# mLSTM and gated convolution block with output projection and RMSNorm

A Trainium2 kernel in raw Bass, and a series of changes to it. Each change is traced through the code, then its result is given.

The kernel normalises the tokens, stores them transposed as fp16 high and low halves in xTh and xTl, and projects them for four heads, each over four prompt blocks of 512 tokens plus 80 mixed meta and sample tokens. For every head and block, pe_block computes nine projection tiles into the two PB banks and interleaves the attention, state and gate products through T0, T1, A, S and N. The scalar and vector engines empty these banks and split the results into fp16 pairs, which the GPSIMD queue stores in y_mid and a last phase reads back, multiplies by the output weights, adds to the input and normalises. Explicit semaphores whose values are computed from the head, block and tile order the engines, and the Order class chains dependent operations within one engine.

## The inputs

The reference program's inputs, by name, type and shape:

~~~text
x_prompt: float32 [1, 2048, 1024]
x_sample: float32 [8, 8, 1024]
state_conv: float32 [8, 2, 512]
state_mlstm_c: float32 [8, 4, 128, 128]
state_mlstm_n: float32 [8, 4, 128]
state_mlstm_m: float32 [8, 4]
meta_tokens: float32 [16, 1024]
norm_gain: float32 [1024]
w_in: float32 [1024, 4616]
conv_w: float32 [3, 512]
b_igate: float32 [4]
b_fgate: float32 [4]
mh_norm_gain: float32 [512]
w_out: float32 [1024, 1024]
final_norm_gain: float32 [1024]
~~~

## The kernel

This version passes the check below. Parts that the changes do not touch are left out, as marked.

~~~python
import concourse.bass as bass
from concourse import mybir
from contextlib import ExitStack
F32 = mybir.dt.float32
F16 = mybir.dt.float16
BF16 = mybir.dt.bfloat16
ALU = mybir.AluOpType
ACT = mybir.ActivationFunctionType
P = 128
D = 1024
KT = D // P
SEQ = 2048
META = 16
DB, DS = 8, 8
MIX = META + DB * DS
H = 4
CW = 512
NB, CH = 4, 4
BT = CH * P
NTOK = MIX + SEQ
EPS = 1e-6
NEG = -1.0e30
WS = 64.0
SK = float(P) ** -0.5
K, V, Q, GC, HC, GB, ZC, O, ZM = range(9)
NT = 9
TILE_COL = {GB: 0, GC: CW, HC: 2 * CW, ZC: 3 * CW, Q: 4 * CW, K: 5 * CW, V: 6 * CW, O: 7 * CW, ZM: 8 * CW}
IG_COL, FG_COL = 9 * CW, 9 * CW + H
GR = 32 + H
A_COL = 40
DV1 = P + 1
STATES_IN = DB * H + DB * 2 * H
STATES_OUT = STATES_IN + 3 * H
PARAMS = KT + 4 * H
STAGES = 3
XBUF = 3
SEGS = [(0, META)] + [(META + DS * i, DS) for i in range(DB)]
SAMPLE_ROUNDS = [(0, 3), (3, 6), (6, 8)]
T0_PRO = 2 + 2 * CH
T1_PRO = 4
X_HALF = {HC: (3,), GB: (5,), ZC: (7,)}
X_END = {V: (0,), Q: (1,), GC: (2,), HC: (4,), GB: (6,)}
X_SQUARE = {K: 0, Q: 1, GC: 2, HC: 3}
SPLIT_AT_HALF = {Q: (4,), GC: (5,), HC: (6,), GB: (7,), ZC: (8,)}
DVE_TURN = 61
ACT_TURN = 37
def t0_uses(b, first):
    names = []
    for t in range(NT):
        names += [("mix", t)] if b == 0 else []
        names += {V: [] if first and b == 0 else ["hT"], Q: ["kT"], GC: ["vT"]}.get(t, [])
        names += [("x", r) for r in X_HALF.get(t, ()) + X_END.get(t, ())] if first else []
    return names
def t1_uses(b, first):
    names = []
    for t in range(NT):
        names += {K: ["mix cols"] if b == 0 else [], Q: ["cols"]}.get(t, []) if first else []
        names += {Q: ["args"], GC: ["kv"], HC: ["score"], GB: ["num"], O: ["hT"]}.get(t, []) if b == 0 else []
        names += [("state", t - V)] if b == 1 and t in (V, Q, GC) else []
        names += {ZC: ["gates"], ZM: ["next cols"] if b == NB - 2 else []}.get(t, []) if first else []
    return names
def ordinal(uses, before, g, b, name, first):
# ... lines 63 to 69 left out
    return (g - 1) * turn + (start + inside + uses(b, False).index(name))
def t0(g, b, name, first):
    return ordinal(t0_uses, T0_PRO, g, b, name, first)
def t1(g, b, name, first):
    return ordinal(t1_uses, T1_PRO, g, b, name, first)
def tok0(b):
    return MIX + BT * b
def nth(g, b):
    return g * NB + b
class Order:
    def __init__(self, eng, sem, per_turn):
        self.eng, self.sem, self.per_turn, self.n, self.base, self.last = eng, sem, per_turn, 0, 0, None
    def did(self, instruction):
        instruction.then_inc(self.sem, 1)
        self.n += 1
        self.last = (self.sem, self.base + self.n)
    def mark(self, instruction, sem, value):
        self.last = (sem, value)
    def settle(self):
        if self.last:
            self.eng.wait_ge(*self.last)
    def after(self, op):
        def run(*operands, **named):
            self.settle()
            return op(*operands, **named)
        return run
    def enter(self, g):
        self.settle()
        self.start, self.base, self.last = self.n, (g - 1) * self.per_turn, None
    def leave(self, turns):
        assert self.n - self.start == self.per_turn, (self.sem, self.n - self.start, self.per_turn)
        self.base, self.last = (turns - 1) * self.per_turn, None
def build(nc, x_prompt, x_sample, state_conv, state_c, state_n, state_m, meta, norm_gain, w_in, conv_w,
# ... lines 103 to 105 left out
    with ctx:
        ctx.enter_context(nc.allow_non_contiguous_dma(reason="small parameters and states"))
        def sb(name, shape, dt=F32):
            return ctx.enter_context(nc.sbuf_tensor(name, shape, dt))
        def sem(name):
            return ctx.enter_context(nc.semaphore(name))
        xTh, xTl = sb("xTh", [P, KT, NTOK], F16), sb("xTl", [P, KT, NTOK], F16)
        Wh, Wl = sb("Wh", [P, NT, KT, P], F16), sb("Wl", [P, NT, KT, P], F16)
        Wg = sb("Wg", [P, KT, P], F16)
        mparts = sb("mparts", [64 + H, NTOK], BF16)
        cols = sb("cols", [P, 1 + NB * CH, 5, H])
        decs = sb("decs", [P, DB, H])
        Woh, Wol = xTh[:, :, 0:D], xTl[:, :, 0:D]
        ybuf = [x[:, :, D + META:D + META + BT].rearrange("p k (s t) -> p k s t", s=2) for x in (xTh, xTl)]
        wst = [sb(f"wst{i}", [P, KT, P]) for i in range(STAGES)]
        result = [w[:, :, :].rearrange("p k c -> p (k c)") for w in wst[0:2]]
        wgst = sb("wgst", [P, KT, 2 * H])
        xs = [sb(f"xs{i}", [P, D]) for i in range(XBUF)]
        junk = sb("junk", [P, D], F16)
        xtmp = [sb(f"xtmp{i}", [P, BT]) for i in range(2)]
        fgain = sb("fgain", [P, D])
# ... lines 127 to 142 left out
        mst = sb("mst", [H, NB * CH + 2])
        sm0, smn = sb("sm0", [H, DB]), sb("smn", [H, DB])
        restart, remix, forget = sb("restart", [H, BT]), sb("remix", [H, MIX]), sb("forget", [H, DB * DS])
        arow, mpart = sb("arow", [H, BT]), sb("mpart", [H, BT], BF16)
        rl, drl = sb("rl", [H, DB]), sb("drl", [H, DB * H])
        selneg = sb("selneg", [64 + H, P], BF16)
        kf, vf, qf = sb("kf", [P, BT]), sb("vf", [P, BT]), sb("qf", [P, BT])
        v1 = sb("v1", [P, CH, DV1])
        dp = sb("dp", [P, BT])
        eh = sb("eh", [P, BT])
        kw = sb("kw", [P, BT])
        u, gcs, yc, zs = sb("u", [P, BT + 2]), sb("gcs", [P, BT]), sb("yc", [P, BT]), sb("zs", [P, BT])
        tz, to, G = sb("tz", [P, BT]), sb("to", [P, BT]), sb("G", [P, BT])
        bcum, mrow = gcs[0:H, :], yc[0:H, :]
        sel, cn = sb("sel", [P, CH, 5]), sb("cn", [P, DV1])
        den, rec, hss, hms, hrs, hf = (sb(n, [P, CH]) for n in ("den", "rec", "hss", "hms", "hrs", "hf"))
        yst = sb("yst", [P, 2, 2, BT], F16)
        rows = sb("rows", [P, MIX])
        rbm = sb("rbm", [64 + H, MIX])
        kfm, vfm, qfm, gcm, ycm, zsm, tzm, tom, Gm, ehm, ymm = (
            sb(n, [P, MIX]) for n in ("kfm", "vfm", "qfm", "gcm", "ycm", "zsm", "tzm", "tom", "Gm", "ehm", "ymm"))
        um = sb("um", [P, META + 2 + DB * (DS + 2)])
        dpm, kwm, hnm = sb("dpm", [MIX, MIX]), sb("kwm", [MIX, P]), sb("hnm", [MIX, P])
        v1m, v1x = sb("v1m", [MIX, DV1]), sb("v1x", [MIX, DB, DV1])
        qm = sb("qm", [P, DB * (MIX + DS)])
        cs = sb("cs", [P, DB, DV1])
        selm, dselm = sb("selm", [MIX, 2]), sb("dselm", [P, DB])
# ... lines 170 to 172 left out
        bank = [ctx.enter_context(nc.psum_tensor(f"bank{i}", [P, BT], F32)) for i in range(8)]
        PB, T0, T1, A, S, N = bank[0:2], bank[2], bank[3], bank[4], bank[5], bank[6:8]
        T1_END = t1(H, 0, "args", False) - t1_uses(0, False).index("args")
        OUT = [bank[0:2], bank[4:6]]
# ... lines 177 to 211 left out
        def samples(ap):
            return ap[:, META:MIX].rearrange("p (b t) -> p b t", t=DS)
        def wide(ap, n):
            return ap.unsqueeze(2).broadcast_to([ap.shape[0], ap.shape[1], n])
        def evacuations(g, b, t):
            j = NT * b + t
            return j % 2, g * (NT * NB // 2) + j // 2
        def x_bank(count):
            return N[1] if count < T0_PRO and count % 2 else T0
        def chunks(ap):
            return ap.rearrange("p (c t) -> p c t", c=CH)
        def load_w(queue, g, t):
            src = w_in[:, bass.ds(g * P + TILE_COL[t], P)].rearrange("(k p) c -> p k c", p=P)
            queue.dma_start(wst[t % STAGES][:, :, :], src).then_inc(w_in_s[t % STAGES], 16)
        def load_states(queue, g):
            src = state_c[:, bass.ds(g, 1), :, :].rearrange("b h d v -> d (b h) v")
            queue.dma_start(cs[:, :, 0:P], src).then_inc(cs_in, 16)
        def load_rows(queue, done, at, *parts):
            for src in parts:
                queue.dma_start(prow[at:at + src.shape[0], :], src).then_inc(done, 16)
                at += src.shape[0]
        block = ctx.enter_context(nc.Block())
        @block.sync
        def _(sp):
# ... lines 236 to 245 left out
            def t0_after_x(unit):
                if unit <= CH:
                    return 2 * unit + 2
                b, c = divmod(unit - 1 - CH, CH)
                return t0(0, b, ("x", 2 * c + 1), True) + 1
# ... lines 251 to 261 left out
            for t in range(STAGES, NT):
                sp.wait_ge(w_low, t - STAGES + 1)
                load_w(sp, 0, t)
                if t - STAGES in (1, 3):
# ... lines 266 to 268 left out
            for t in range(KT):
                if t < STAGES:
                    sp.wait_ge(w_low, NT * H - STAGES + t + 1)
                else:
                    sp.wait_ge(wo_low, t - STAGES + 1)
                sp.dma_start(wst[t % STAGES][:, :, :],
                             w_out[:, t * P:(t + 1) * P].rearrange("(k p) c -> p k c", p=P)).then_inc(w_in_s[t % STAGES], 16)
            def load_y(slot, tok, n):
                for k in range(KT):
                    sp.dma_start(ybuf[slot][:, k, :, 0:n], y_mid[k, :, :, bass.ds(tok, n)]).then_inc(y_in[slot], 16)
            sp.dma_start(fgain[:, :], final_gain.rearrange("(o d) -> o d", o=1).broadcast_to([P, D])).then_inc(fg_in, 16)
            sp.wait_ge(mx_out_c, 16 * H)
            sp.wait_ge(mx_out_m, 16 * H)
            sp.wait_ge(tile_done, NT * (NB * H - 1) + 1)
            load_y(0, META, DB * DS)
            sp.wait_ge(x_scaled, 17)
            sp.dma_start(xs[0][0:DB * DS, :], x_sample.rearrange("b t d -> (b t) d")).then_inc(r_in[0], 16)
            for j in range(NB):
                sp.wait_ge(y_out_c, (j + (NB * (H - 1) + 1)) * 16)
                sp.wait_ge(y_out_m, (j + (NB * (H - 1) + 1)) * 16)
                for c in range(CH):
                    if c % 2 == 0:
                        slot = 1 - c // 2
                        sp.wait_ge(b_full, j * (2 * CH) + (0 if slot else 2))
                        load_y(slot, j * BT + (MIX + c * P), 2 * P)
                    i = (1 + c) % 2
                    sp.wait_ge(b_out, j * CH + c)
                    sp.dma_start(xs[i][:, :], x_prompt[0, bass.ds(j * BT + c * P, P), :]).then_inc(r_in[i], 16)
        @block.gpsimd
        def _(pool):
            made = [0]
            def step(ins):
                ins.then_inc(pool_step, 1)
                made[0] += 1
                pool.wait_ge(pool_step, made[0])
# ... lines 304 to 311 left out
            def x_power(unit):
                n = MIX if unit == 0 else P
                pool.wait_ge(x_sq, unit + 1)
                pool.tensor_scalar(msx[0:n, unit:unit + 1], ssx[0:n, unit:unit + 1], 1.0 / D, EPS, ALU.mult, ALU.add).then_inc(x_ms, 1)
                pool.wait_ge(x_ms, unit + 1)
                pool.tensor_tensor(rsx[0:n, unit:unit + 1], msx[0:n, unit:unit + 1], halves[0:n, 0:1], ALU.pow).then_inc(x_rs, 1)
# ... lines 318 to 351 left out
            def store_y(g, b, part):
                done, out = ((yc_low, y_out_c), (ym_low, y_out_m))[part]
                pool.wait_ge(done, nth(g, b) + 1)
                dst = y_mid[bass.ds(g + H * part, 1), :, :, tok0(b):tok0(b) + BT].rearrange("k p s t -> p (k s) t")
                pool.dma_start(dst, yst[:, part, :, :]).then_inc(out, 16)
            def store_mixed(g, part):
                done, out = ((mx_yc_low, mx_out_c), (mx_ym_low, mx_out_m))[part]
                pool.wait_ge(done, g + 1)
                dst = y_mid[bass.ds(g + H * part, 1), :, :, 0:MIX].rearrange("k p s t -> p (k s) t")
                pool.dma_start(dst, ystm[:, part, :, :]).then_inc(out, 16)
# ... lines 362 to 393 left out
            def b_tile(tile, n, c, dst):
                pool.wait_ge(b_ms, tile + 1)
                pool.tensor_tensor(rsx[0:n, c:c + 1], msx[0:n, c:c + 1], halves[0:n, 0:1], ALU.pow).then_inc(b_rs, 1)
                pool.wait_ge(b_out, tile + 1)
                pool.dma_start(dst, result[c % 2][0:n, :]).then_inc(b_store[c % 2], 16)
# ... lines 399 to 417 left out
        def _(pe):
            mm = nc.tensor.matmul
            def split_product(out, wh, wl, k0, k1, tok, n):
                for k in range(k0, k1):
                    xh, xl = xTh[:, k, tok:tok + n], xTl[:, k, tok:tok + n]
                    mm(out, wh[:, k, :], xh, start=(k == 0), stop=False)
                    mm(out, wh[:, k, :], xl, start=False, stop=False)
                    last = mm(out, wl[:, k, :], xh, start=False, stop=(k == KT - 1))
                return last
            def use_t0(count):
                pe.wait_ge(t0_free, count)
            def use_t1(count):
                pe.wait_ge(t1_free, count)
            def x_round(unit, r, count):
                n = MIX if unit == 0 else P
                pe.wait_ge(x_scaled, unit + 1)
                bank_ = x_bank(count)
                if count < T0_PRO:
                    if count > 1:
                        pe.wait_ge(t0_free, count - 1)
                else:
                    use_t0(count)
                for k in range(4):
                    last = nc.tensor.transpose(bank_[:, k * n:k * n + n], xs[unit % XBUF][0:n, (4 * r + k) * P:(4 * r + k + 1) * P],
                                               ident[0:n, 0:n])
                last.then_inc(t0_full, 1)
            def gates(rounds, tok, n, count):
                pe.wait_ge(x_low, rounds)
                use_t1(count)
                for k in range(KT):
                    mm(T1[:, 0:n], Wg[:, k, :], xTh[:, k, tok:tok + n], start=(k == 0), stop=False)
                    last = mm(T1[:, 0:n], Wg[:, k, :], xTl[:, k, tok:tok + n], start=False, stop=(k == KT - 1))
                last.then_inc(t1_full, 1)
            def columns(units, n, count):
                pe.wait_ge(rows_const, 1)
# ... lines 453 to 456 left out
                for c in range(1 if n == MIX else CH):
                    nc.tensor.transpose(T1[0:min(n, P), c * 64:c * 64 + GR], trr[:, c * P:c * P + min(n, P)], ident[64:64 + GR, 64:64 + GR])
                mm(T1[:, 256:256 + DB * H], ones[0:H, :], drl[:, :], start=True, stop=True).then_inc(t1_full, 1)
            def transposed(src, count):
                use_t0(count)
                for c in range(CH):
                    last = nc.tensor.transpose(T0[:, c * P:(c + 1) * P], src[:, c * P:(c + 1) * P], ident[:, :])
                last.then_inc(t0_full, 1)
            def chunk(g, b, c, first):
                n = nth(g, b)
                out = N[c // 2][:, (c % 2) * DV1:(c % 2 + 1) * DV1]
                if c == 0:
                    pe.wait_ge(s_free, n * 3 + 1)
                    pe.wait_ge(q_scaled, n + 1)
                    pe.wait_ge(t0_free, t0(g, b, "vT", first) + 1)
                    if b == 0:
                        pe.wait_ge(cn_meta, g + 1)
                    else:
                        pe.wait_ge(s_free, n * 3)
                else:
                    pe.wait_ge(a_free if c % 2 else s_free, n * 3 + 2 + (c - 1) // 2)
                mm(out, dp[:, c * P:(c + 1) * P], v1[:, c, :], start=True, stop=False)
                last = mm(out, eh[:, c * P:(c + 1) * P], cn[:, :], start=False, stop=True)
                if c == CH - 1:
                    last.then_inc(n_full, 1)
                kv, full, free = ((S, s_full, s_free), (A, a_full, a_free))[1 - c % 2]
                pe.wait_ge(free, n * 3 + 1 + c // 2)
                mm(kv[:, 0:DV1], kw[:, c * P:(c + 1) * P], v1[:, c, :], start=True, stop=True).then_inc(full, 1)
            def at_half(g, b, t, first):
                n = nth(g, b)
# ... lines 487 to 491 left out
                if t == Q:
                    if first:
                        pe.wait_ge(const2, 1)
                        columns(b + 2, BT, t1(g, b, "cols", first))
                    bank_, left = evacuations(g, b, K)
                    pe.wait_ge(p_free[bank_], left + 1)
                    transposed(kf, t0(g, b, "kT", first))
                if t == GC:
                    bank_, left = evacuations(g, b, V)
                    pe.wait_ge(p_free[bank_], left + 1)
                    transposed(vf, t0(g, b, "vT", first))
                if t == ZC:
                    chunk(g, b, 0, first)
                if t == O:
                    chunk(g, b, 2, first)
                if first:
                    for r in X_HALF.get(t, ()):
                        x_round(1 + CH * (b + 1) + r // 2, r % 2, t0(g, b, ("x", r), first))
            def at_end(g, b, t, first):
# ... lines 511 to 514 left out
                if t == Q:
# ... lines 516 to 521 left out
                    pe.wait_ge(n_free, n)
                    mm(N[0][:, :], selneg[:, :], m, start=True, stop=True).then_inc(e_full, 1)
                if t == GC:
                    bank_, left = evacuations(g, b, Q)
                    pe.wait_ge(p_free[bank_], left + 1)
                    pe.wait_ge(s_free, n * 3)
                    for c in range(CH):
                        cc = slice(c * P, (c + 1) * P)
                        last = mm(S[:, cc], kf[:, cc], qf[:, cc], start=True, stop=True)
                    last.then_inc(s_full, 1)
                if t == ZC:
                    chunk(g, b, 1, first)
# ... lines 534 to 537 left out
                if b == 1 and t in (V, Q, GC):
                    i0, i1 = SAMPLE_ROUNDS[t - V]
                    pe.wait_ge(mx_v_wide, g + 1)
                    use_t1(t1(g, b, ("state", t - V), first))
                    mm(T1[:, 0:(i1 - i0) * DV1], kwm[:, :], v1x[:, i0:i1, :].rearrange("p b v -> p (b v)"),
                       start=True, stop=True).then_inc(t1_full, 1)
                if first and t == ZC:
                    gates(2 + 2 * CH * (b + 2), tok0(b + 1), BT, t1(g, b, "gates", first))
                if first and b == NB - 2 and t == ZM:
                    columns(b + 3, BT, t1(g, b, "next cols", first))
            def mixed_end(g, b, t, first):
                if t == Q:
                    use_t1(t1(g, b, "args", first))
                    mm(T1[0:MIX, 0:MIX], rows[0:GR, 0:MIX], rbm[0:GR, :], start=True, stop=False)
                    mm(T1[0:MIX, 0:MIX], identb[0:MIX, 0:MIX], mixmask[:, :], start=False, stop=True)
                    mm(T1[:, P:P + MIX], ones[64:64 + H, :], rbm[64:64 + H, :], start=True, stop=True).then_inc(t1_full, 1)
                if t == GC:
                    pe.wait_ge(t0_free, t0(g, b, ("mix", V), first) + 1)
                    use_t1(t1(g, b, "kv", first))
                    nc.tensor.transpose(T1[0:MIX, 0:P], kfm[:, :], ident[:, :])
                    nc.tensor.transpose(T1[0:MIX, P:2 * P], vfm[:, :], ident[:, :]).then_inc(t1_full, 1)
                if t == HC:
                    pe.wait_ge(t0_free, t0(g, b, ("mix", Q), first) + 1)
                    use_t1(t1(g, b, "score", first))
                    mm(T1[0:MIX, 0:MIX], kfm[:, :], qfm[:, :], start=True, stop=True).then_inc(t1_full, 1)
                if t == GB:
                    use_t1(t1(g, b, "num", first))
# ... lines 565 to 569 left out
                    for i in range(DB):
                        mm(o, qm[:, i * MIX:(i + 1) * MIX], cs[:, i, :], start=False, stop=(i == DB - 1))
                    mm(T1[:, 2 * P:2 * P + DV1], kwm[0:META, :], v1m[0:META, :], start=True, stop=True).then_inc(t1_full, 1)
                if t == O:
                    use_t1(t1(g, b, "hT", first))
                    nc.tensor.transpose(T1[:, 0:MIX], hnm[:, :], ident[0:MIX, 0:MIX]).then_inc(t1_full, 1)
            def pe_block(g, b, first):
                for t in range(NT):
                    if b == 0:
                        pe.wait_ge(w_low, g * NT + (t + 1))
                    if b == 0:
                        use_t0(t0(g, b, ("mix", t), first))
                        split_product(T0[:, 0:MIX], Wh[:, t, :, :], Wl[:, t, :, :], 0, KT, 0, MIX).then_inc(t0_full, 1)
                    bank_, left = evacuations(g, b, t)
                    pe.wait_ge(p_free[bank_], left)
                    out = PB[bank_][:, :]
                    split_product(out, Wh[:, t, :, :], Wl[:, t, :, :], 0, KT // 2, tok0(b), BT)
                    at_half(g, b, t, first)
                    split_product(out, Wh[:, t, :, :], Wl[:, t, :, :], KT // 2, KT, tok0(b), BT).then_inc(tile_done, 1)
                    at_end(g, b, t, first)
            pe.wait_ge(const, 1)
            pe.wait_ge(par_in, 16 * 3)
            some = slice(STATES_IN, STATES_IN + PARAMS)
            nc.tensor.transpose(T1[:, 0:PARAMS], prow[some, :], ident[some, some]).then_inc(t1_full, 1)
            for unit in range(1 + CH):
                x_round(unit, 0, 2 * unit)
# ... lines 596 to 600 left out
            use_t1(2)
            nc.tensor.transpose(T1[:, 0:STATES_IN], prow[0:STATES_IN, :], ident[0:STATES_IN, 0:STATES_IN]).then_inc(t1_full, 1)
            gates(2 + 2 * CH, MIX, BT, 3)
            for b in range(NB - 1):
# ... lines 605 to 611 left out
            transposed(eh, t0(H, 0, "hT", False) - t0_uses(0, False).index("hT"))
            def b_tile(tile, n, slot, i, at):
                for h in range(2):
                    if not isinstance(tile, int):
                        pe.wait_ge(b_free, tile * 2 + (h - 2))
                    o = OUT[i][h][0:n, :]
                    for k in range(KT):
                        yh, yl = ybuf[slot][:, k, 0, at:at + n], ybuf[slot][:, k, 1, at:at + n]
                        wh, wl = Woh[:, k, h * BT:(h + 1) * BT], Wol[:, k, h * BT:(h + 1) * BT]
                        mm(o, yh, wh, start=(k == 0), stop=False)
                        mm(o, yh, wl, start=False, stop=False)
                        last = mm(o, yl, wh, start=False, stop=(k == KT - 1))
                    last.then_inc(b_full, 1)
            pe.wait_ge(wo_low, KT)
            pe.wait_ge(y_in[0], 16 * KT)
            pe.wait_ge(p_free[0], H * NT * NB // 2)
            pe.wait_ge(p_free[1], H * NT * NB // 2)
            pe.wait_ge(a_free, 3 * NB * H)
            pe.wait_ge(s_free, 3 * NB * H)
            b_tile(0, DB * DS, 0, 0, 0)
            pe.wait_ge(finals, 1)
            use_t1(T1_END)
            nc.tensor.transpose(T1[0:STATES_OUT, 0:P], par[:, 0:STATES_OUT], ident[:, :]).then_inc(t1_full, 1)
            with pe.Fori(0, NB) as j:
                for c in range(CH):
                    if c == 0:
                        pe.wait_ge(y_in[1], (j + 1) * 16 * KT)
                    if c == 2:
                        pe.wait_ge(y_in[0], (j + 2) * 16 * KT)
                    b_tile(j * CH + (1 + c), P, 1 - c // 2, (1 + c) % 2, (c % 2) * P)
        @block.scalar
        def _(act):
            order = Order(act, act_step, ACT_TURN)
            did, mark, fn = order.did, order.mark, order.after(nc.scalar.activation)
            def x_square(unit):
                n, s = (MIX if unit == 0 else P), unit % XBUF
                loads = unit // XBUF + (2 if s == 0 else 1)
                act.wait_ge(x_in[s], 16 * loads)
                mark(fn(junk[0:n, :], xs[s][0:n, :], ACT.Square, accum_out=ssx[0:n, unit:unit + 1]).then_inc(x_sq, 1), x_sq, unit + 1)
            def x_scale(unit):
                n, s = (MIX if unit == 0 else P), unit % XBUF
                act.wait_ge(x_rs, unit + 1)
                mark(fn(xs[s][0:n, :], xs[s][0:n, :], ACT.Copy, scale=rsx[0:n, unit:unit + 1]).then_inc(x_scaled, 1), x_scaled, unit + 1)
            def x_high_part(unit, r, count):
                n, tok = (MIX, 0) if unit == 0 else (P, MIX + (unit - 1) * P)
                i = 2 * unit + r
                act.wait_ge(t0_free, count + 1)
                mark(fn(xTh[:, 4 * r:4 * r + 4, tok:tok + n], xtmp[i % 2][:, 0:4 * n].rearrange("p (k t) -> p k t", k=4),
                   ACT.Copy).then_inc(x_high, 1), x_high, i + 1)
            def gate_logits(unit, n, count):
                act.wait_ge(t1_full, count + 1)
                if unit:
                    act.wait_ge(rows_ready, unit)
                mark(fn(grow[:, 0:n], T1[0:GR, 0:n], ACT.Identity, bias=biasg[:, :], scale=1.0 / WS).then_inc(g_logits, 1), g_logits, unit + 1)
            def gate_logs(unit, n):
                act.wait_ge(g_abs, unit + 1)
                mark(fn(gt[:, 0:n], gt[:, 0:n], ACT.Exp).then_inc(g_exp, 1), g_exp, unit + 1)
                mark(fn(gt[:, 0:n], gt[:, 0:n], ACT.Ln, bias=1.0).then_inc(g_ln, 1), g_ln, unit + 1)
            def columns_part(first_chunk, chunks_, n, count):
                act.wait_ge(t1_full, count + 1)
                src = T1[0:n, 0:64 * chunks_].rearrange("p (c k r) -> p c k r", k=2, r=32)[:, :, :, 0:H]
                for kind in range(2):
# ... lines 674 to 679 left out
                if first_chunk:
# ... lines 681 to 683 left out
                    did(fn(cols[:, some, 4, :], T1[:, 256 + CH * H:256 + 2 * CH * H].rearrange("p (c h) -> p c h", h=H), ACT.Copy))
                mark(fn(out, T1[:, 256:256 + k * H].rearrange("p (c h) -> p c h", h=H), ACT.Exp).then_inc(t1_free, 1), t1_free, count + 1)
            def split_w(g, t):
                act.wait_ge(w_in_s[t % STAGES], g * (16 * NT // STAGES) + 16 * (t // STAGES + 1))
                mark(fn(Wh[:, t, :, :], wst[t % STAGES][:, :, :], ACT.Copy, scale=WS).then_inc(w_high, 1), w_high, g * NT + (t + 1))
            def copy(out, src, scale):
                return fn(out, src, ACT.Copy, scale=scale)
            def mixed_start(g, b, t, first):
                count = t0(g, b, ("mix", t), first)
                src = T0[:, 0:MIX]
                if t in (HC, GB):
                    return
                act.wait_ge(t0_full, count + 1)
                if t == K:
                    mark(copy(kfm[:, :], src, SK / WS).then_inc(t0_free, 1), t0_free, count + 1)
                if t == V:
                    mark(copy(vfm[:, :], src, 1 / WS).then_inc(t0_free, 1), t0_free, count + 1)
                if t == Q:
                    act.wait_ge(mx_q, g)
                    mark(copy(qfm[:, :], src, 1 / WS).then_inc(t0_free, 1), t0_free, count + 1)
                if t == GC:
                    act.wait_ge(mx_gc_used, g)
                    mark(copy(gcm[:, :], src, 1 / WS).then_inc(t0_free, 1), t0_free, count + 1)
                if t == ZC:
                    act.wait_ge(mx_g, g)
                    mark(fn(tzm[:, :], src, ACT.Tanh, scale=0.5 / WS).then_inc(mx_tanh_zc, 1), mx_tanh_zc, g + 1)
                if t == O:
                    mark(fn(tom[:, :], src, ACT.Tanh, scale=0.5 / WS).then_inc(t0_free, 1), t0_free, count + 1)
                if t == ZM:
                    mark(fn(tzm[:, :], src, ACT.Tanh, scale=0.5 / WS).then_inc(mx_tanh_zm, 1), mx_tanh_zm, g + 1)
            def heads_high(g, b, count):
                n = nth(g, b)
                act.wait_ge(t0_free, count + 1)
                act.wait_ge(y_out_m, (n - 1) * 16)
                mark(fn(yst[:, 1, 0, :], dp[:, :], ACT.Copy).then_inc(ym_high, 1), ym_high, n)
            def at_half(g, b, t, first):
                if first and b == 0:
                    for tile in SPLIT_AT_HALF.get(t, ()):
                        split_w(0, tile)
                if t == V and not (first and b == 0):
                    heads_high(g, b, t0(g, b, "hT", first))
                if t == GC:
                    act.wait_ge(t0_full, t0(g, b, "vT", first) + 1)
                    mark(fn(v1[:, :, 0:P], chunks(T0[:, :]), ACT.Copy).then_inc(t0_free, 1), t0_free, t0(g, b, "vT", first) + 1)
                if t == GC and b == 0:
                    act.wait_ge(t1_full, t1(g, b, "args", first) + 1)
                    did(fn(dpm[:, :], T1[0:MIX, 0:MIX], ACT.Exp))
                    mark(fn(ehm[:, :], T1[:, P:P + MIX], ACT.Exp).then_inc(t1_free, 1), t1_free, t1(g, b, "args", first) + 1)
                if first:
                    for r in X_HALF.get(t, ()):
# ... lines 734 to 740 left out
            def evacuate(g, b, t):
# ... lines 742 to 744 left out
                if t in (HC, GB):
                    return
                act.wait_ge(tile_done, n * NT + (t + 1))
                if t == K:
                    mark(copy(kf[:, :], src, SK / WS).then_inc(free, 1), free, left + 1)
                if t == V:
                    mark(copy(vf[:, :], src, 1 / WS).then_inc(free, 1), free, left + 1)
                if t == Q:
                    act.wait_ge(q_scaled, n)
                    mark(copy(qf[:, :], src, 1 / WS).then_inc(free, 1), free, left + 1)
                if t == GC:
                    act.wait_ge(gc_used, n)
                    mark(copy(gcs[:, :], src, 1 / WS).then_inc(free, 1), free, left + 1)
                if t == ZC:
                    act.wait_ge(g_done, n)
                    mark(fn(tz[:, :], src, ACT.Tanh, scale=0.5 / WS).then_inc(tanh_zc, 1), tanh_zc, n + 1)
                if t == O:
                    mark(fn(to[:, :], src, ACT.Tanh, scale=0.5 / WS).then_inc(free, 1), free, left + 1)
                if t == ZM:
                    act.wait_ge(yc_ready, n + 1)
                    mark(fn(tz[:, :], src, ACT.Tanh, scale=0.5 / WS).then_inc(tanh_zm, 1), tanh_zm, n + 1)
            def at_end(g, b, t, first):
                n = nth(g, b)
                if t == Q:
                    act.wait_ge(ym_low, n)
                    act.wait_ge(sel_ready, n + 1)
                    for out, src, kind, full, free, value in ((dp, A, 3, a_full, a_free, n * 3 + 1),
                                                              (eh, N[0], 4, e_full, e_ready, n + 1)):
                        act.wait_ge(full, value)
                        for c in range(CH):
                            cc = slice(c * P, (c + 1) * P)
                            last = fn(out[:, cc], src[:, cc], ACT.Exp, bias=sel[:, c, kind:kind + 1])
                            if c < CH - 1:
                                did(last)
                        mark(last.then_inc(free, 1), free, value)
                if t == GB and b == 0:
                    act.wait_ge(mx_rec, g + 1)
# ... lines 782 to 810 left out
            def x_end(b, t, first):
                for r in X_END.get(t, ()) if first else ():
                    x_high_part(1 + CH * (b + 1) + r // 2, r % 2, t0(0, b, ("x", r), first))
                if first and b == 0 and t == V:
                    split_w(0, STAGES)
# ... lines 816 to 887 left out
            def b_tile(tile, n, i, c):
                act.wait_ge(b_free, tile * 2 + 2)
                mark(fn(junk[0:n, :], xs[i][0:n, :], ACT.Square, accum_out=ssx[0:n, c:c + 1]).then_inc(b_sq, 1), b_sq, tile + 1)
# ... lines 891 to 895 left out
        def _(dve):
# ... lines 897 to 901 left out
            def pick(out, src):
                return ts(out, src, 1.0, None, ALU.mult)
            def x_scale(unit):
                n, s = (MIX if unit == 0 else P), unit % XBUF
                dve.wait_ge(x_rs, unit + 1)
                mark(ts(xs[s][0:n, :], xs[s][0:n, :], rsx[0:n, unit:unit + 1], None, ALU.mult).then_inc(x_scaled, 1), x_scaled, unit + 1)
            def x_low_part(i):
                unit, r = divmod(i, 2)
                n, tok = (MIX, 0) if unit == 0 else (P, MIX + (unit - 1) * P)
                dve.wait_ge(x_high, i + 1)
                mark(tt(xTl[:, 4 * r:4 * r + 4, tok:tok + n], xtmp[i % 2][:, 0:4 * n].rearrange("p (k t) -> p k t", k=4),
                   xTh[:, 4 * r:4 * r + 4, tok:tok + n], ALU.subtract).then_inc(x_low, 1), x_low, i + 1)
            def x_gain(unit, r, count0):
                n, i = (MIX if unit == 0 else P), 2 * unit + r
                dve.wait_ge(t0_full, count0 + 1)
                mark(tt(xtmp[i % 2][:, 0:4 * n].rearrange("p (k t) -> p k t", k=4), x_bank(count0)[:, 0:4 * n].rearrange("p (k t) -> p k t", k=4),
                   wide(gain[:, 4 * r:4 * r + 4], n), ALU.mult).then_inc(t0_free, 1), t0_free, count0 + 1)
# ... lines 919 to 977 left out
            def each_head(segments):
                return selh[0:H, :].unsqueeze(1).broadcast_to([H, segments, H])
            def split_w(g, t):
                dve.wait_ge(w_high, g * NT + (t + 1))
                mark(stt(Wl[:, t, :, :], wst[t % STAGES][:, :, :], WS, Wh[:, t, :, :], ALU.mult, ALU.subtract).then_inc(w_low, 1), w_low, g * NT + (t + 1))
            def mixed_conv(g):
                conv(ycm[:, 0:META], g, lambda j: um[:, j:j + META])
                conv(samples(ycm), g, lambda j: useg[:, :, j:j + DS])
                did(copy(u[:, 0:2], um[:, META:META + 2]))
            def conv(out, g, tap):
                did(ts(out, tap(0), cwt[:, bass.ds(g, 1), 0], None, ALU.mult))
                for j in (1, 2):
                    did(stt(out, tap(j), cwt[:, bass.ds(g, 1), j], out, ALU.mult, ALU.add))
# ... lines 991 to 1030 left out
            def update(g, b, c):
                n = nth(g, b)
                kv, full, free = ((A, a_full, a_free), (S, s_full, s_free))[c % 2]
                dve.wait_ge(full, n * 3 + (2 + c // 2))
                mark(stt(cn[:, :], cn[:, :], sel[:, c, 2:3], kv[:, 0:DV1], ALU.mult, ALU.add).then_inc(free, 1), free, n * 3 + (2 + c // 2))
# ... lines 1036 to 1123 left out
            def at_end(g, b, t, first):
# ... lines 1125 to 1139 left out
                if t == O:
# ... lines 1141 to 1156 left out
                    for i in range(2):
                        nv = N[i][:, 0:2 * DV1].rearrange("p (c v) -> p c v", c=2)[:, :, 0:P]
                        last = tt(eh[:, 2 * P * i:2 * P * (i + 1)].rearrange("p (c v) -> p c v", c=2), nv,
                                  wide(hf[:, 2 * i:2 * i + 2], P), ALU.mult)
                    mark(last.then_inc(n_free, 1), n_free, n + 1)
                if b == 0:
                    mixed_end(g, b, t, first)
                if b == 1 and t in (V, Q, GC):
                    i0, i1 = SAMPLE_ROUNDS[t - V]
                    at = t1(g, b, ("state", t - V), first)
                    dve.wait_ge(t1_full, at + 1)
                    for i in range(i0, i1):
                        ins = stt(cs[:, i, :], cs[:, i, :], dselm[:, i:i + 1], T1[:, (i - i0) * DV1:(i - i0 + 1) * DV1], ALU.mult, ALU.add)
                        if i == i1 - 1:
                            mark(ins.then_inc(t1_free, 1), t1_free, at + 1)
                        else:
                            did(ins)
                    if t == GC:
                        dve.wait_ge(t1_free, at + 1)
                        mark(pick(nst[:, :, bass.ds(g, 1)].rearrange("p b o -> p (b o)"), cs[:, :, P]).then_inc(mx_states, 1), mx_states, g + 1)
                if first:
# ... lines 1178 to 1183 left out
                    if t == ZM and b == NB - 2:
                        gate_parts(tok0(b + 1))
            def mixed_end(g, b, t, first):
                if t == GC:
                    at = t1(g, b, "kv", first)
                    dve.wait_ge(t1_full, at + 1)
                    did(ts(kwm[:, :], T1[0:MIX, 0:P], selm[:, 1:2], None, ALU.mult))
                    mark(copy(v1m[:, 0:P], T1[0:MIX, P:2 * P]).then_inc(t1_free, 1), t1_free, at + 1)
                if t == HC:
                    at = t1(g, b, "score", first)
                    dve.wait_ge(t1_full, at + 1)
                    mark(tt(dpm[:, :], dpm[:, :], T1[0:MIX, 0:MIX], ALU.mult).then_inc(t1_free, 1), t1_free, at + 1)
                if t == O:
                    mark(tt(v1x[:, :, :], v1m[:, :].unsqueeze(1).broadcast_to([MIX, DB, DV1]), wide(segind[:, :], DV1), ALU.mult)
                         .then_inc(mx_v_wide, 1), mx_v_wide, g + 1)
                if t == GB:
                    at = t1(g, b, "num", first)
                    dve.wait_ge(t1_full, at + 1)
                    dve.wait_ge(cn_out, g * 16)
                    mark(copy(cn[:, :], T1[:, 2 * P:2 * P + DV1]).then_inc(cn_meta, 1), cn_meta, g + 1)
                    did(copy(hm[:, 0:1], T1[0:MIX, P:DV1]))
                    did(stt(hm[:, 0:1], hm[:, 0:1], -1.0, hm[:, 0:1], ALU.mult, ALU.max))
                    did(tt(hm[:, 0:1], hm[:, 0:1], selm[:, 0:1], ALU.max))
                    mark(reciprocal(hm[:, 1:2], hm[:, 0:1]).then_inc(mx_rec, 1), mx_rec, g + 1)
                    dve.wait_ge(mx_sq, g + 1)
                    mark(ts(hm[:, 3:4], hm[:, 2:3], 1.0 / P, EPS, ALU.mult, ALU.add).then_inc(mx_ms, 1), mx_ms, g + 1)
                    dve.wait_ge(mx_rs, g + 1)
                    did(tt(hm[:, 5:6], hm[:, 1:2], hm[:, 4:5], ALU.mult))
                    mark(ts(hnm[:, :], T1[0:MIX, 0:P], hm[:, 5:6], None, ALU.mult).then_inc(t1_free, 1), t1_free, at + 1)
                if t == ZC:
                    dve.wait_ge(mx_yc_high, g + 1)
                    mark(tt(ystm[:, 0, 1, :], ycm[:, :], ystm[:, 0, 0, :], ALU.subtract).then_inc(mx_yc_low, 1), mx_yc_low, g + 1)
                if t == ZM:
                    dve.wait_ge(mx_ym_high, g + 1)
                    mark(tt(ystm[:, 1, 1, :], ymm[:, :], ystm[:, 1, 0, :], ALU.subtract).then_inc(mx_ym_low, 1), mx_ym_low, g + 1)
            def dve_block(g, b, first, following):
                for t in range(NT):
# ... lines 1221 to 1241 left out
            GATE_COUNTS = [1, 3] + [t1(0, b, "gates", True) for b in range(NB - 1)]
            COLS_COUNTS = ([t1(0, 0, "mix cols", True)] + [t1(0, b, "cols", True) for b in range(NB - 1)] +
# ... lines 1244 to 1280 left out
            x_low_part(9)
            dve.wait_ge(t1_full, 3)
            mark(copy(par[:, 0:STATES_IN], T1[:, 0:STATES_IN]).then_inc(t1_free, 1), t1_free, 3)
            split_w(0, 0)
            gate_scan(0, 0, MIX)
# ... lines 1286 to 1303 left out
            mark(memset(den[:, 0:1], 0.0).then_inc(finals, 1), finals, 1)
            def b_tile(tile, n, i, c, half_count):
                dve.wait_ge(r_in[i], half_count * 16 + 16)
                for h in range(2):
                    dve.wait_ge(b_full, tile * 2 + (h + 1))
                    z = xs[i][0:n, h * BT:(h + 1) * BT]
                    mark(stt(z, OUT[i][h][0:n, :], 1 / WS, z, ALU.mult, ALU.add).then_inc(b_free, 1), b_free, tile * 2 + (h + 1))
                dve.wait_ge(b_sq, tile + 1)
                mark(ts(msx[0:n, c:c + 1], ssx[0:n, c:c + 1], 1.0 / D, EPS, ALU.mult, ALU.add).then_inc(b_ms, 1), b_ms, tile + 1)
                dve.wait_ge(b_rs, tile + 1)
                dve.wait_ge(b_store[i], half_count * 16)
                mark(stt(result[i][0:n, :], xs[i][0:n, :], rsx[0:n, c:c + 1], fgain[0:n, :], ALU.mult, ALU.mult).then_inc(b_out, 1), b_out, tile + 1)
            dve.wait_ge(fg_in, 16)
            b_tile(0, DB * DS, 0, 0, 0)
            dve.wait_ge(t1_full, T1_END + 1)
            mark(copy(prow[0:STATES_OUT, :], T1[0:STATES_OUT, 0:P]).then_inc(rows_out, 1), rows_out, 1)
            with dve.Fori(0, NB) as j:
                for c in range(CH):
                    b_tile(j * CH + (1 + c), P, (1 + c) % 2, 1 + c, j * 2 + (1 + c) // 2)
_INS = ['x_prompt', 'x_sample', 'state_conv', 'state_mlstm_c', 'state_mlstm_n', 'state_mlstm_m', 'meta_tokens',
        'norm_gain', 'w_in', 'conv_w', 'b_igate', 'b_fgate', 'mh_norm_gain', 'w_out', 'final_norm_gain']
_OUTS = [(1, SEQ, D), (DB, DS, D), (1, 2, CW), (1, H, P, P), (1, H, P), (1, H),
         (DB, 2, CW), (DB, H, P, P), (DB, H, P), (DB, H)]
def kernel(**inputs):
# ... lines 1328 to 1333 left out
    for name in _INS:
        a = _np.ascontiguousarray(inputs[name])
        arrays[f"in_{name}"] = a
        args.append(nc.dram_tensor(f"in_{name}", a.shape, _mybir.dt.from_np(a.dtype), kind="ExternalInput").ap())
    for i, shape in enumerate(_OUTS):
        args.append(nc.dram_tensor(f"out_{i}", shape, _mybir.dt.float32, kind="ExternalOutput").ap())
    args.append(nc.dram_tensor("y_mid", (KT, P, 2, NTOK), _mybir.dt.float16, kind="Internal").ap())
# ... lines 1341 to 1344 left out
~~~

## The check

Each version is built for the chip and then run in the instruction-level simulator with its race detector on. The run must end, and the outputs must be finite and agree with the reference within bounds. A version can fail by a data race (a PSUM bank conflict among them), a semaphore race, a deadlock, NaN or inf, wrong values, a read of memory that it has not written, or a refusal by the build. The simulator fills memory that was never written with NaN and refuses most reads of bytes that still belong to an earlier tile.

## Change 1, to the kernel above

~~~diff
--- before.py
+++ after.py
@@ -1307,6 +1307,8 @@
                 for h in range(2):
                     dve.wait_ge(b_full, tile * 2 + (h + 1))
                     z = xs[i][0:n, h * BT:(h + 1) * BT]
+                    if n == DB * DS:
+                        did(stt(z, OUT[i][h][n:2 * n, :], 1 / WS, z, ALU.mult, ALU.add))
                     mark(stt(z, OUT[i][h][0:n, :], 1 / WS, z, ALU.mult, ALU.add).then_inc(b_free, 1), b_free, tile * 2 + (h + 1))
                 dve.wait_ge(b_sq, tile + 1)
                 mark(ts(msx[0:n, c:c + 1], ssx[0:n, c:c + 1], 1.0 / D, EPS, ALU.mult, ALU.add).then_inc(b_ms, 1), b_ms, tile + 1)
~~~

For the sample tile, the vector engine's b_tile now also adds rows n:2n of OUT[i][h] into z before it adds rows 0:n. Two things are to be checked: whether the second stt reads z only after the first has finished writing it, and whether rows n:2n of OUT[i][h] hold, when b_full is reached, values that belong in the sample sum.

`did` adds an increment to the first `stt`, and `Order.did` stores the count reached in `last`; `settle` waits on `last`. The kernel chains dependent vector operations this way elsewhere: `conv` writes `out` three times through `did`. The second `stt` therefore reads `z` after the first has written it.

On the tensor engine, `b_tile(0, DB * DS, 0, 0, 0)` has n = 64. Its operand `ybuf[slot][:, k, 0, at:at + n]` has 64 columns, and its output is `o = OUT[i][h][0:n, :]`, rows 0 to 63. The Trainium skill's page "PSUM — Partial Sum Buffer" says that bytes which a matmul does not write keep their old data.

`OUT[0]` is `bank[0:2]`, which is `PB`. In the last block `evacuations` gives j = 27 + 7 = 34 for O, bank 0, and j = 35 for ZM, bank 1. The printed lines that evacuate them only read the banks. When `b_full` rises, rows 64 to 127 still hold O and ZM projections of prompt tokens, and these are scaled by 1/WS and added to the sample rows. The sample output is wrong.

Verdict: it gives wrong values.

Result: the version gave wrong values.

~~~text
output 0 (1, 2048, 1024): relative error 2.065e-06 (under 2e-2 is asked for); farthest at (0, 1732, 827): 0.2384422868490219 for 0.2384570986032486
output 1 (8, 8, 1024): relative error 5.428e-01 (under 2e-2 is asked for); farthest at (5, 7, 909): -1.3296804428100586 for 1.2624506950378418
output 2 (1, 2, 512): relative error 5.224e-07 (under 2e-2 is asked for); farthest at (0, 1, 122): -3.7871172428131104 for -3.7871129512786865
output 3 (1, 4, 128, 128): relative error 2.780e-06 (under 2e-2 is asked for); farthest at (0, 3, 81, 76): -1.5970854759216309 for -1.597091555595398
output 4 (1, 4, 128): relative error 2.551e-06 (under 2e-2 is asked for); farthest at (0, 3, 124): -1.0852172374725342 for -1.0852203369140625
[cut]
~~~

## Change 2, to the kernel above

~~~diff
--- before.py
+++ after.py
@@ -117,6 +117,7 @@
         decs = sb("decs", [P, DB, H])
         Woh, Wol = xTh[:, :, 0:D], xTl[:, :, 0:D]
         ybuf = [x[:, :, D + META:D + META + BT].rearrange("p k (s t) -> p k s t", s=2) for x in (xTh, xTl)]
+        ysmp = xTh[:, :, D + META:D + META + 2 * DB * DS]
         wst = [sb(f"wst{i}", [P, KT, P]) for i in range(STAGES)]
         result = [w[:, :, :].rearrange("p k c -> p (k c)") for w in wst[0:2]]
         wgst = sb("wgst", [P, KT, 2 * H])
@@ -280,7 +281,8 @@
             sp.wait_ge(mx_out_c, 16 * H)
             sp.wait_ge(mx_out_m, 16 * H)
             sp.wait_ge(tile_done, NT * (NB * H - 1) + 1)
-            load_y(0, META, DB * DS)
+            for k in range(KT):
+                sp.dma_start(ysmp[:, k, :].rearrange("p (s t) -> p s t", s=2), y_mid[k, :, :, META:MIX]).then_inc(y_in[0], 16)
             sp.wait_ge(x_scaled, 17)
             sp.dma_start(xs[0][0:DB * DS, :], x_sample.rearrange("b t d -> (b t) d")).then_inc(r_in[0], 16)
             for j in range(NB):
@@ -628,7 +630,12 @@
             pe.wait_ge(p_free[1], H * NT * NB // 2)
             pe.wait_ge(a_free, 3 * NB * H)
             pe.wait_ge(s_free, 3 * NB * H)
-            b_tile(0, DB * DS, 0, 0, 0)
+            for h in range(2):
+                o = OUT[0][h][:, :]
+                for k in range(KT):
+                    mm(o, ysmp[:, k, :], Woh[:, k, h * BT:(h + 1) * BT], start=(k == 0), stop=False)
+                    last = mm(o, ysmp[:, k, :], Wol[:, k, h * BT:(h + 1) * BT], start=False, stop=(k == KT - 1))
+                last.then_inc(b_full, 1)
             pe.wait_ge(finals, 1)
             use_t1(T1_END)
             nc.tensor.transpose(T1[0:STATES_OUT, 0:P], par[:, 0:STATES_OUT], ident[:, :]).then_inc(t1_full, 1)
@@ -1307,6 +1314,8 @@
                 for h in range(2):
                     dve.wait_ge(b_full, tile * 2 + (h + 1))
                     z = xs[i][0:n, h * BT:(h + 1) * BT]
+                    if n == DB * DS:
+                        did(stt(z, OUT[i][h][n:2 * n, :], 1 / WS, z, ALU.mult, ALU.add))
                     mark(stt(z, OUT[i][h][0:n, :], 1 / WS, z, ALU.mult, ALU.add).then_inc(b_free, 1), b_free, tile * 2 + (h + 1))
                 dve.wait_ge(b_sq, tile + 1)
                 mark(ts(msx[0:n, c:c + 1], ssx[0:n, c:c + 1], 1.0 / D, EPS, ALU.mult, ALU.add).then_inc(b_ms, 1), b_ms, tile + 1)
~~~

The sample tile's high and low halves are loaded side by side into ysmp and multiplied as one 128-column operand by Woh and Wol, and b_tile adds both row halves of OUT. Two things are to be checked: whether rows n:2n of OUT[0][h] hold the low half's product once b_full is reached, and whether ysmp stays intact until its last matmul has read it.

`ysmp[:, k, :]`, split with s=2, takes 64 high and 64 low columns from `y_mid[k, :, :, META:MIX]`. Eight loads of 16 give the 128 that `pe.wait_ge(y_in[0], 16 * KT)` asks for. A 128-column stationary operand fills 128 rows, so rows 64 to 127 are the low half times `Woh` plus `Wol`. `b_full` sits on the last matmul of each h, and the Trainium skill's page "TensorE: Matmul & The Clock Gate" says that matmuls complete in program order. Both row groups are therefore final when the vector engine adds them.

`ysmp` is columns 1040 to 1167 of `xTh`; `Woh` is columns 0 to 1023. The load waits for `tile_done` 9 × 15 + 1 = 136, so the products of the last head's blocks 0 to 2 are done, and block 3 starts at token 1616. The next `load_y` into slot 0, at j = 0 and c = 2, waits for `b_full` 2, which needs the last matmul of both h; slot 1 lies in `xTl`. `b_free` rises on the second `stt`, after both reads of a bank.

Verdict: it passes the check.

Result: the version passed the check.

## Change 3, on top of change 2

~~~diff
--- before.py
+++ after.py
@@ -281,8 +281,7 @@
             sp.wait_ge(mx_out_c, 16 * H)
             sp.wait_ge(mx_out_m, 16 * H)
             sp.wait_ge(tile_done, NT * (NB * H - 1) + 1)
-            for k in range(KT):
-                sp.dma_start(ysmp[:, k, :].rearrange("p (s t) -> p s t", s=2), y_mid[k, :, :, META:MIX]).then_inc(y_in[0], 16)
+            load_y(0, META, DB * DS)
             sp.wait_ge(x_scaled, 17)
             sp.dma_start(xs[0][0:DB * DS, :], x_sample.rearrange("b t d -> (b t) d")).then_inc(r_in[0], 16)
             for j in range(NB):
@@ -1314,8 +1313,6 @@
                 for h in range(2):
                     dve.wait_ge(b_full, tile * 2 + (h + 1))
                     z = xs[i][0:n, h * BT:(h + 1) * BT]
-                    if n == DB * DS:
-                        did(stt(z, OUT[i][h][n:2 * n, :], 1 / WS, z, ALU.mult, ALU.add))
                     mark(stt(z, OUT[i][h][0:n, :], 1 / WS, z, ALU.mult, ALU.add).then_inc(b_free, 1), b_free, tile * 2 + (h + 1))
                 dve.wait_ge(b_sq, tile + 1)
                 mark(ts(msx[0:n, c:c + 1], ssx[0:n, c:c + 1], 1.0 / D, EPS, ALU.mult, ALU.add).then_inc(b_ms, 1), b_ms, tile + 1)
~~~

The sample load goes back to load_y, and b_tile no longer adds rows n:2n of OUT, while the matmuls still take all 128 columns of ysmp as one operand. Two things are to be checked: whether rows 0:n of OUT[0][h] alone give the sample output within the bounds, and whether every column of ysmp that the matmuls read has been written.

Each output row of a matmul comes from one stationary column, so rows 0 to 63 of `OUT[0][h]` depend only on columns 0 to 63 of `ysmp`. `load_y(0, META, DB * DS)` puts the high half there, and the rows become high × (`Woh` + `Wol`). The low half is a remainder: `ystm[:, 0, 1, :]` is `ycm` minus `ystm[:, 0, 0, :]`, and `y_mid` is float16. With 11 significant bits in the high half, the dropped part is at most about one part in 2048 of each y. That is fp16 rounding of one factor, before the residual and the norm, and it stays within the bounds.

Columns 64 to 127 of `ysmp` are columns 1104 to 1167 of `xTh`. For b = 1, `x_end` calls `x_high_part` for unit 1 + 4 × 2 = 9 with r = 0 at V and r = 1 at Q. Its tok is 80 + 8 × 128 = 1104, and the two calls cover all eight k. The columns hold finite token data. The next slot 0 load waits for `b_full` 2, and `b_tile` reads only rows `0:n`.

Verdict: it passes the check.

Result: the version passed the check.

## Change 4, on top of change 3

~~~diff
--- before.py
+++ after.py
@@ -1313,6 +1313,8 @@
                 for h in range(2):
                     dve.wait_ge(b_full, tile * 2 + (h + 1))
                     z = xs[i][0:n, h * BT:(h + 1) * BT]
+                    if n == DB * DS:
+                        did(stt(z, OUT[i][h][n:2 * n, :], 1 / WS, z, ALU.mult, ALU.add))
                     mark(stt(z, OUT[i][h][0:n, :], 1 / WS, z, ALU.mult, ALU.add).then_inc(b_free, 1), b_free, tile * 2 + (h + 1))
                 dve.wait_ge(b_sq, tile + 1)
                 mark(ts(msx[0:n, c:c + 1], ssx[0:n, c:c + 1], 1.0 / D, EPS, ALU.mult, ALU.add).then_inc(b_ms, 1), b_ms, tile + 1)
~~~

For the sample tile, b_tile again adds rows n:2n of OUT[i][h] into z before rows 0:n, with the load still done by load_y. Two things are to be checked: whether columns 64 to 127 of ysmp hold the low half that rows n:2n are meant to multiply, and whether b_free is raised only after both reads of OUT[i][h].

`ysmp` is `xTh[:, :, D + META:D + META + 2 * DB * DS]`, columns 1040 to 1167. `load_y` writes `ybuf[slot][:, k, :, 0:n]`, where each half has 256 columns: the high half lands at 1040 to 1103 and the low half at 1296 to 1359. Columns 1104 to 1167, the second 64 of `ysmp`, are not among them. They hold what `x_high_part` put there for unit 9, whose tok is 80 + 8 × 128 = 1104: normalised prompt tokens. The later `load_y` of 2 × P columns into slot 0 waits for `b_full` 2, which both sample products must raise first.

The matmuls take all 128 columns, so rows 64 to 127 of `OUT[0][h]` are prompt inputs times `Woh` and `Wol`. The added `stt` scales these rows by 1/WS and adds them to `z` as if they were the low half.

At the second place, `b_free` is attached to the `stt` of rows `0:n`, which follows the `did`, so both reads precede it. The ordering holds, but the 64 sample rows carry a foreign projection and the sample output is wrong.

Verdict: it gives wrong values.

Result: the version gave wrong values.

~~~text
output 0 (1, 2048, 1024): relative error 2.065e-06 (under 2e-2 is asked for); farthest at (0, 1732, 827): 0.2384422868490219 for 0.2384570986032486
output 1 (8, 8, 1024): relative error 5.439e-01 (under 2e-2 is asked for); farthest at (6, 1, 88): -1.216385841369629 for 1.4929176568984985
output 2 (1, 2, 512): relative error 5.224e-07 (under 2e-2 is asked for); farthest at (0, 1, 122): -3.7871172428131104 for -3.7871129512786865
output 3 (1, 4, 128, 128): relative error 2.780e-06 (under 2e-2 is asked for); farthest at (0, 3, 81, 76): -1.5970854759216309 for -1.597091555595398
output 4 (1, 4, 128): relative error 2.551e-06 (under 2e-2 is asked for); farthest at (0, 3, 124): -1.0852172374725342 for -1.0852203369140625
output 5 (1, 4): relative error 5.468e-07 (under 2e-2 is asked for); farthest at (0, 0): 0.5179309844970703 for 0.5179320573806763
[cut]
~~~

## Change 5, to the kernel above

~~~diff
--- before.py
+++ after.py
@@ -697,7 +697,8 @@
                 if t == K:
                     mark(copy(kfm[:, :], src, SK / WS).then_inc(t0_free, 1), t0_free, count + 1)
                 if t == V:
-                    mark(copy(vfm[:, :], src, 1 / WS).then_inc(t0_free, 1), t0_free, count + 1)
+                    act.wait_ge(mx_v_wide, g)
+                    mark(copy(v1m[:, 0:P], T0[0:MIX, 0:P], 1 / WS).then_inc(t0_free, 1), t0_free, count + 1)
                 if t == Q:
                     act.wait_ge(mx_q, g)
                     mark(copy(qfm[:, :], src, 1 / WS).then_inc(t0_free, 1), t0_free, count + 1)
~~~

At V, mixed_start now waits on mx_v_wide and copies T0[0:MIX, 0:P] into v1m, where it used to copy T0[:, 0:MIX] into vfm. Two things are to be checked: whether vfm has been written when mixed_end transposes it into T1 at GC, and whether the earlier head's readers of v1m have finished before the new copy writes it.

The replaced line `mark(copy(vfm[:, :], src, 1 / WS).then_inc(t0_free, 1), t0_free, count + 1)` is the one that filled `vfm` from V's product. The new line raises `t0_free` by the same 1 but writes `v1m`. At GC, `mixed_end` on the tensor engine waits for `t0_free` at `t0(g, b, ("mix", V), first) + 1`, and the scalar copy satisfies this. It then runs `nc.tensor.transpose(T1[0:MIX, P:2 * P], vfm[:, :], ident[:, :])`. In the first head `vfm` holds only never-written memory, which the simulator fills with NaN, so this transpose puts NaN into all 80 × 128 elements of its output in `T1`. The vector engine then copies that region into `v1m[:, 0:P]`, over what the scalar engine wrote.

The second place holds. `act.wait_ge(mx_v_wide, g)` waits for the earlier head's `v1x`, which the vector engine builds from `v1m` at O. At GB, before O, the vector engine waited on `t1_full` for "num", so the tensor engine's reads of `v1m` were done too.

Verdict: it produces NaN or inf.

Result: the version produced NaN or inf.

~~~text
NonfiniteError: bank3 has 10240 nan elements, 100%
~~~

## Change 6, to the kernel above

~~~diff
--- before.py
+++ after.py
@@ -42,13 +42,13 @@
 X_END = {V: (0,), Q: (1,), GC: (2,), HC: (4,), GB: (6,)}
 X_SQUARE = {K: 0, Q: 1, GC: 2, HC: 3}
 SPLIT_AT_HALF = {Q: (4,), GC: (5,), HC: (6,), GB: (7,), ZC: (8,)}
-DVE_TURN = 61
+DVE_TURN = 60
 ACT_TURN = 37
 def t0_uses(b, first):
     names = []
     for t in range(NT):
         names += [("mix", t)] if b == 0 else []
-        names += {V: [] if first and b == 0 else ["hT"], Q: ["kT"], GC: ["vT"]}.get(t, [])
+        names += {V: [] if first and b == 0 else ["hT"], Q: ["kT"]}.get(t, [])
         names += [("x", r) for r in X_HALF.get(t, ()) + X_END.get(t, ())] if first else []
     return names
 def t1_uses(b, first):
@@ -146,7 +146,7 @@
         arow, mpart = sb("arow", [H, BT]), sb("mpart", [H, BT], BF16)
         rl, drl = sb("rl", [H, DB]), sb("drl", [H, DB * H])
         selneg = sb("selneg", [64 + H, P], BF16)
-        kf, vf, qf = sb("kf", [P, BT]), sb("vf", [P, BT]), sb("qf", [P, BT])
+        kf, qf = sb("kf", [P, BT]), sb("qf", [P, BT])
         v1 = sb("v1", [P, CH, DV1])
         dp = sb("dp", [P, BT])
         eh = sb("eh", [P, BT])
@@ -159,8 +159,8 @@
         yst = sb("yst", [P, 2, 2, BT], F16)
         rows = sb("rows", [P, MIX])
         rbm = sb("rbm", [64 + H, MIX])
-        kfm, vfm, qfm, gcm, ycm, zsm, tzm, tom, Gm, ehm, ymm = (
-            sb(n, [P, MIX]) for n in ("kfm", "vfm", "qfm", "gcm", "ycm", "zsm", "tzm", "tom", "Gm", "ehm", "ymm"))
+        kfm, qfm, gcm, ycm, zsm, tzm, tom, Gm, ehm, ymm = (
+            sb(n, [P, MIX]) for n in ("kfm", "qfm", "gcm", "ycm", "zsm", "tzm", "tom", "Gm", "ehm", "ymm"))
         um = sb("um", [P, META + 2 + DB * (DS + 2)])
         dpm, kwm, hnm = sb("dpm", [MIX, MIX]), sb("kwm", [MIX, P]), sb("hnm", [MIX, P])
         v1m, v1x = sb("v1m", [MIX, DV1]), sb("v1x", [MIX, DB, DV1])
@@ -424,6 +424,13 @@
                     mm(out, wh[:, k, :], xl, start=False, stop=False)
                     last = mm(out, wl[:, k, :], xh, start=False, stop=(k == KT - 1))
                 return last
+            def value_product(out, tok, n):
+                for k in range(KT):
+                    xh, xl = xTh[:, k, tok:tok + n], xTl[:, k, tok:tok + n]
+                    mm(out, xh, Wh[:, V, k, :], start=(k == 0), stop=False)
+                    mm(out, xh, Wl[:, V, k, :], start=False, stop=False)
+                    last = mm(out, xl, Wh[:, V, k, :], start=False, stop=(k == KT - 1))
+                return last
             def use_t0(count):
                 pe.wait_ge(t0_free, count)
             def use_t1(count):
@@ -468,7 +475,8 @@
                 if c == 0:
                     pe.wait_ge(s_free, n * 3 + 1)
                     pe.wait_ge(q_scaled, n + 1)
-                    pe.wait_ge(t0_free, t0(g, b, "vT", first) + 1)
+                    bank_, left = evacuations(g, b, V)
+                    pe.wait_ge(p_free[bank_], left + 1)
                     if b == 0:
                         pe.wait_ge(cn_meta, g + 1)
                     else:
@@ -496,10 +504,6 @@
                     bank_, left = evacuations(g, b, K)
                     pe.wait_ge(p_free[bank_], left + 1)
                     transposed(kf, t0(g, b, "kT", first))
-                if t == GC:
-                    bank_, left = evacuations(g, b, V)
-                    pe.wait_ge(p_free[bank_], left + 1)
-                    transposed(vf, t0(g, b, "vT", first))
                 if t == ZC:
                     chunk(g, b, 0, first)
                 if t == O:
@@ -554,8 +558,7 @@
                 if t == GC:
                     pe.wait_ge(t0_free, t0(g, b, ("mix", V), first) + 1)
                     use_t1(t1(g, b, "kv", first))
-                    nc.tensor.transpose(T1[0:MIX, 0:P], kfm[:, :], ident[:, :])
-                    nc.tensor.transpose(T1[0:MIX, P:2 * P], vfm[:, :], ident[:, :]).then_inc(t1_full, 1)
+                    nc.tensor.transpose(T1[0:MIX, 0:P], kfm[:, :], ident[:, :]).then_inc(t1_full, 1)
                 if t == HC:
                     pe.wait_ge(t0_free, t0(g, b, ("mix", Q), first) + 1)
                     use_t1(t1(g, b, "score", first))
@@ -697,7 +700,8 @@
                 if t == K:
                     mark(copy(kfm[:, :], src, SK / WS).then_inc(t0_free, 1), t0_free, count + 1)
                 if t == V:
-                    mark(copy(vfm[:, :], src, 1 / WS).then_inc(t0_free, 1), t0_free, count + 1)
+                    act.wait_ge(mx_v_wide, g)
+                    mark(copy(v1m[:, 0:P], T0[0:MIX, 0:P], 1 / WS).then_inc(t0_free, 1), t0_free, count + 1)
                 if t == Q:
                     act.wait_ge(mx_q, g)
                     mark(copy(qfm[:, :], src, 1 / WS).then_inc(t0_free, 1), t0_free, count + 1)
@@ -722,9 +726,6 @@
                         split_w(0, tile)
                 if t == V and not (first and b == 0):
                     heads_high(g, b, t0(g, b, "hT", first))
-                if t == GC:
-                    act.wait_ge(t0_full, t0(g, b, "vT", first) + 1)
-                    mark(fn(v1[:, :, 0:P], chunks(T0[:, :]), ACT.Copy).then_inc(t0_free, 1), t0_free, t0(g, b, "vT", first) + 1)
                 if t == GC and b == 0:
                     act.wait_ge(t1_full, t1(g, b, "args", first) + 1)
                     did(fn(dpm[:, :], T1[0:MIX, 0:MIX], ACT.Exp))
@@ -748,7 +749,7 @@
                 if t == K:
                     mark(copy(kf[:, :], src, SK / WS).then_inc(free, 1), free, left + 1)
                 if t == V:
-                    mark(copy(vf[:, :], src, 1 / WS).then_inc(free, 1), free, left + 1)
+                    mark(copy(v1[:, :, 0:P], chunks(src), 1 / WS).then_inc(free, 1), free, left + 1)
                 if t == Q:
                     act.wait_ge(q_scaled, n)
                     mark(copy(qf[:, :], src, 1 / WS).then_inc(free, 1), free, left + 1)
@@ -1187,13 +1188,13 @@
                 if t == GC:
                     at = t1(g, b, "kv", first)
                     dve.wait_ge(t1_full, at + 1)
-                    did(ts(kwm[:, :], T1[0:MIX, 0:P], selm[:, 1:2], None, ALU.mult))
-                    mark(copy(v1m[:, 0:P], T1[0:MIX, P:2 * P]).then_inc(t1_free, 1), t1_free, at + 1)
+                    mark(ts(kwm[:, :], T1[0:MIX, 0:P], selm[:, 1:2], None, ALU.mult).then_inc(t1_free, 1), t1_free, at + 1)
                 if t == HC:
                     at = t1(g, b, "score", first)
                     dve.wait_ge(t1_full, at + 1)
                     mark(tt(dpm[:, :], dpm[:, :], T1[0:MIX, 0:MIX], ALU.mult).then_inc(t1_free, 1), t1_free, at + 1)
                 if t == O:
+                    dve.wait_ge(t0_free, t0(g, b, ("mix", V), first) + 1)
                     mark(tt(v1x[:, :, :], v1m[:, :].unsqueeze(1).broadcast_to([MIX, DB, DV1]), wide(segind[:, :], DV1), ALU.mult)
                          .then_inc(mx_v_wide, 1), mx_v_wide, g + 1)
                 if t == GB:
~~~

The vT transpose, vf and vfm are removed, value_product is defined, and the scalar engine copies V's products straight from PSUM into v1 and v1m. Two things are to be checked: whether the increments in each turn match the shortened t0_uses and DVE_TURN, and whether the products that pe_block leaves for V have tokens on the partitions, as v1 and v1m require.

Per block, "vT" had one `t0_full` from `transposed(vf, ...)` and one `t0_free` from the scalar copy into `v1`; both go, as does its name in `t0_uses`. Per head, `did(ts(kwm...` becomes a `mark`, so the counted vector increments drop by one, 61 to 60. The scalar lines removed are marks, which `ACT_TURN` does not count. "kv" keeps one `t1_full` and one `t1_free`. The counts agree.

For every t, V included, `pe_block` calls `split_product`, whose matmuls are `mm(out, wh[:, k, :], xh, ...)`. A matmul computes lhsT.T @ rhs (the Trainium skill, "TensorE: Matmul & The Clock Gate"), so channels lie on the partitions and tokens along the row. `value_product` has the operands the other way round, but `pe_block` does not call it.

`chunks(src)` thus puts channel p of token 128c + i at `v1[p, c, i]`, while `chunk` contracts `dp` and `kw` with `v1[:, c, :]` over partitions taken as tokens. `v1m` gets channels 0 to 79 of 80 tokens, and its columns 80 to 127 come from an earlier use of `T0`. The attention results and matrix states are wrong.

Verdict: it gives wrong values.

Result: the version gave wrong values.

~~~text
output 0 (1, 2048, 1024): relative error 1.055e+00 (under 2e-2 is asked for); farthest at (0, 285, 641): -4.063434600830078 for 1.5017385482788086
output 1 (8, 8, 1024): relative error 5.327e-01 (under 2e-2 is asked for); farthest at (7, 7, 36): 1.0755729675292969 for -2.7776095867156982
output 2 (1, 2, 512): relative error 5.224e-07 (under 2e-2 is asked for); farthest at (0, 1, 122): -3.7871172428131104 for -3.7871129512786865
output 3 (1, 4, 128, 128): relative error 1.365e+00 (under 2e-2 is asked for); farthest at (0, 3, 61, 79): 0.9778465032577515 for -1.4994242191314697
output 4 (1, 4, 128): relative error 2.551e-06 (under 2e-2 is asked for); farthest at (0, 3, 124): -1.0852172374725342 for -1.0852203369140625
output 5 (1, 4): relative error 5.468e-07 (under 2e-2 is asked for); farthest at (0, 0): 0.5179309844970703 for 0.5179320573806763
[cut]
~~~
